# A change to a kernel

A Trainium2 kernel in raw Bass. Each change is traced through the code before it is run; then its result is given, and at the end why.

## The inputs

From the reference program:

~~~python
D_MODEL = 1024
BATCH = 1
SEQ = 1024
DEPTH = 1
DEC_BATCH = 1
DEC_SEQ = 64
PAST_LEN = 512
CHUNK = 64
Q_BLOCK = 128
N_MEM = 256
EPS = 1e-6
BRANCH_W = D_MODEL // 2
N_BRANCH = 3
SB_HEADS = 8
SB_DIM = BRANCH_W // SB_HEADS
SB_W = SB_HEADS * SB_DIM
GLA_HEADS = 4
GLA_DK = 64
GLA_DV = BRANCH_W // GLA_HEADS
GLA_K = GLA_HEADS * GLA_DK
GLA_V = GLA_HEADS * GLA_DV
GLA_RANK = 16
GLA_TAU = 16.0
MEM_HEADS = 4
MEM_DIM = BRANCH_W // MEM_HEADS
MEM_W = MEM_HEADS * MEM_DIM
SPLITS = (SB_W, SB_W, SB_W, GLA_K, GLA_K, GLA_V, GLA_RANK, GLA_V, MEM_W, N_BRANCH * D_MODEL)
IN_W = SB_W * 3 + GLA_K * 2 + GLA_V * 2 + GLA_RANK + MEM_W + N_BRANCH * D_MODEL
N_GROUPS = 4
EXPERTS_PER_GROUP = 8
N_EXPERTS = N_GROUPS * EXPERTS_PER_GROUP
TOP_K = 2
D_EXPERT = D_MODEL // 2
MOE_BLOCK = 128
kernel_name = 'hybrid_stream_sb_gla_hmoe_step'
~~~

The reference program's inputs, by name, type and shape:

~~~text
x_prompt: float32 [1, 1024, 1024]
x_sample: float32 [1, 64, 1024]
mem_prompt: float32 [1, 256, 1024]
cache_sb_k: float32 [1, 1, 512, 8, 64]
cache_sb_v: float32 [1, 1, 512, 8, 64]
state_gla: float32 [1, 1, 4, 64, 128]
cache_mem_k: float32 [1, 1, 256, 4, 128]
cache_mem_v: float32 [1, 1, 256, 4, 128]
norm_mix: float32 [1, 1024]
w_in: float32 [1, 1024, 6672]
w_gla_a2: float32 [1, 16, 256]
b_gla_a: float32 [1, 256]
gla_norm: float32 [1, 512]
norm_mem: float32 [1, 1024]
w_mem_kv: float32 [1, 1024, 1024]
w_branch: float32 [1, 3, 512, 1024]
w_out: float32 [1, 1024, 1024]
norm_ffn: float32 [1, 1024]
w_coarse: float32 [1, 1024, 4]
b_coarse: float32 [1, 4]
w_fine: float32 [1, 4, 1024, 8]
b_fine: float32 [1, 4, 8]
w_e_gate: float32 [1, 32, 1024, 512]
w_e_up: float32 [1, 32, 1024, 512]
w_e_down: float32 [1, 32, 512, 1024]
norm_final: float32 [1024]
~~~

## The kernel

This version passes the check below. Parts that the changes do not touch are left out, as marked.

~~~python
from contextlib import ExitStack
import concourse.bass as bass
from concourse import mybir
F32 = mybir.dt.float32
F32R = mybir.dt.float32r
BF16 = mybir.dt.bfloat16
I32 = mybir.dt.int32
U32 = mybir.dt.uint32
ACT = mybir.ActivationFunctionType
ALU = mybir.AluOpType
AX = mybir.AxisListType
P = 128
D = 1024
KC = D // P
SEQ, DEC = 1024, 64
T = SEQ + DEC
NT = 9
FULL = SEQ // P
# ... lines 19 to 23 left out
BW = 512
# ... lines 25 to 31 left out
OVER = (2 * T) // (MAIN + 1)
SLOTS = (NE + OVER) * P
def rows_of(t):
    return P if t < FULL else DEC
# ... lines 36 to 46 left out
def three_pass(nc, out, parts, opens=True, closes=True):
    for i, (wh, wl, xh, xl) in enumerate(parts):
        nc.tensor.matmul(out, wl, xh, start=(opens and i == 0), stop=False)
        nc.tensor.matmul(out, wh, xl, start=False, stop=False)
        last = nc.tensor.matmul(out, wh, xh, start=False, stop=(closes and i == len(parts) - 1))
    return last
def build(nc, io, stop_after=99):
# ... lines 54 to 58 left out
    htd = nc.dram_tensor("ffn_rows", (T, D), F32).ap()
# ... lines 60 to 62 left out
    def at(name, shape, dt, off):
        uid[0] += 1
        return nc.alloc_sbuf_tensor_at(f"{name}_{uid[0]}", shape, dt, offset=BASE + off)
    BASE = 16512
    TW = T * 4
    XH, XL = 0, KC * TW
    OS = 2 * KC * TW
    OG, OM = OS + 4 * TW, OS + 8 * TW
    RING = OS + 12 * TW
    CON = RING + 9 * 4096
    R2 = CON + 4096
    END = 212800
    xhi = at("xhi", [P, KC, T], F32R, XH)
    xlo = at("xlo", [P, KC, T], F32R, XL)
    o_sb = at("o_sb", [P, 4, T], F32, OS)
    o_gla = at("o_gla", [P, 4, T], F32, OG)
    o_mem = at("o_mem", [P, 4, T], F32, OM)
    ident = at("ident", [P, P], F32, CON)
    below = at("below", [P, P], F32, CON + 512)
    above = at("above", [P, P], F32, CON + 1024)
    ones = at("ones", [P, P], F32, CON + 1536)
    stat = at("stat", [P, 64], F32, CON + 2048)
    nbias = at("nbias", [P, 64], F32, CON + 2304)
    glrT = at("glrT", [P, T], F32, R2)
    R3 = R2 + TW
    def sems(ctx, prefix, names):
        return [ctx.semaphore(f"{prefix}_{n}") for n in names.split()]
    HW = SBH // 2
    kTh = at("kTh", [P, HW, T], F32R, OG)
    kTl = at("kTl", [P, HW, T], F32R, OG + 4 * TW)
    vn = at("vn", [P, NT, BW], F32, OG + 8 * TW)
    Q0 = OG + 8 * TW + 18432
    qh = [at("qh", [P, T], F32R, Q0 + 2 * TW * i) for i in range(2)]
    ql = [at("ql", [P, T], F32R, Q0 + TW + 2 * TW * i) for i in range(2)]
# ... lines 97 to 100 left out
    kn = at("kn", [P, BW], F32, Q0 + 16384)
# ... lines 102 to 105 left out
    xt = at("xt", [P, D], F32, R2 + 8192)
# ... lines 107 to 118 left out
    over = at("over", [P, T - DEC], BF16, SUF0 + 8192)
# ... lines 120 to 124 left out
    neverd = at("neverd", [P, DEC], BF16, CON + 2816)
# ... lines 126 to 138 left out
    for t, (hp, x) in enumerate(rounds):
        first = fill[-1][-1] + 1 if fill else 0
        k = PAST + DEC if x == "d" else (x + 1) * P
# ... lines 142 to 152 left out
    spans = lambda n: [(0, 512), (512, DEC)] if rounds[owner[n]][1] == "d" else (
# ... lines 154 to 162 left out
    with ExitStack() as own, Stage(nc) as ctx:
        zz = [own.enter_context(nc.psum_tensor(f"scores{i}", [P, 1024], F32)) for i in range(2)]
        tb = own.enter_context(nc.psum_tensor("turned", [P, 1024], F32))
        mix = own.enter_context(nc.psum_tensor("mixed", [P, 1024], F32))
        half = lambda t, i: t[:, 512 * i:512 * i + 512]
        def extent(t, f):
            x, i = rounds[t][1], fill[t].index(f)
            if x == "d":
                return (DEC, P) if i else (P, 512)
            return P, 256 * min(2, x + 1 - 2 * i)
        OBK, PQ = half(mix, 0), half(mix, 1)
        ckbank = lambda hp: PQ if hp else half(tb, 1)
        place_in_block = lambda b, g: [1, 2, 0][g] if b == 0 else g
        gain_in, x_in, const, squared, inverted, rooted, normed, xturned, xhigh, xlow, kwh, kwl, vwh, vwl, \
            kprod, vprod, kcopied, vcopied, kturned, khigh, klow, kstored, vstored, masks = sems(
                ctx, "kv", "gain_in x_in const squared inverted rooted normed xturned xhigh xlow kwh kwl vwh vwl kprod vprod "
                "kcopied vcopied kturned khigh klow kstored vstored masks")
        wk_in = sems(ctx, "wk", "0 1 2 3")
        wv_in = sems(ctx, "wv", "0 1 2 3")
        wq_in, ck_in, cv_in, qwh, qwl, qprod, ckturned, pahigh, palow, glrd, qbuilt = sems(
            ctx, "q", "wq_in ck_in cv_in qwh qwl qprod ckturned pahigh palow glrd qbuilt")
        scored, sdone, scanned, tfilled, tcopied, used, ocopied, overlaid = sems(
            ctx, "sb", "scored sdone scanned tfilled tcopied used ocopied overlaid")
        early_in, late_in, last_in, vcol_in, vdiffed, lastdiffed, cvdiffed, vlast, vzeroed = sems(
            ctx, "vd", "early_in late_in last_in vcol_in vdiffed lastdiffed cvdiffed vlast vzeroed")
# ... lines 188 to 197 left out
        def _(sp):
            def x_load(t):
                if t:
                    sp.wait_ge(normed, t)
                sp.dma_start(xt[0:rows_of(t), :], xp[t * P:t * P + P, :] if t < FULL else xs[:, :]).then_inc(x_in, 16)
# ... lines 203 to 205 left out
            def column(x):
                row = vout[x * P + P - 1:x * P + P, :] if x < FULL else vouts[DEC - 1:DEC, :]
                sp.wait_ge(vstored, 16 * x + 16) if x < FULL else sp.wait_ge(vlast, 16)
# ... lines 209 to 215 left out
            def shift(dst, j0, j1, sem):
                sp.dma_start(dst[1:113, :, :], vn[0:112, j0:j1, :]).then_inc(sem, 16)
                sp.dma_start(dst[113:P, :, :], vn[112:P - 1, j0:j1, :]).then_inc(sem, 16)
                i0 = max(j0, 1)
                sp.dma_start(dst[0:1, i0 - j0:, :], vn[P - 1:P, i0 - 1:j1 - 1, :]).then_inc(sem, 16)
# ... lines 221 to 225 left out
            for t in range(NT):
# ... lines 227 to 236 left out
                sp.wait_ge(kcopied, t + 1)
                sp.dma_start(kout[t * P:t * P + P, :] if t < FULL else kouts[:, :], kn[0:r, :]).then_inc(kstored, 16)
# ... lines 239 to 241 left out
                sp.wait_ge(vcopied, t + 1)
                sp.dma_start(vout[t * P:t * P + P, :] if t < FULL else vouts[:, :],
                             vn[0:r, t, :]).then_inc(vstored if t < FULL else vlast, 16)
            last = vsh[1][:, 5, :]
            sp.dma_start(last[1:49, :], vn[0:48, FULL, :]).then_inc(last_in, 16)
            sp.dma_start(last[49:DEC, :], vn[48:DEC - 1, FULL, :]).then_inc(last_in, 16)
# ... lines 248 to 261 left out
            sp.wait_ge(kstored, 16 * NT)
            sp.wait_ge(vstored, 16 * FULL)
# ... lines 264 to 271 left out
        def _(pool):
# ... lines 273 to 286 left out
            pool.wait_ge(masks, 1)
# ... lines 288 to 293 left out
            pool.wait_ge(kcopied, NT)
            pool.drain()
            nc.gpsimd.memset(vsh[0][0:1, 0, :], 0.0).then_inc(vzeroed, 1)
            pool.wait_ge(vprod, NT)
            nc.gpsimd.memset(over[:, 0:T - DEC - P], 0.0)
            nc.gpsimd.memset(cvsh[0:1, 0, :], 0.0)
            pool.drain()
            nc.gpsimd.affine_select(out=over[:, T - DEC - P:T - DEC], in_=ones[:, :], compare_op=ALU.is_ge, fill=0.0,
# ... lines 302 to 306 left out
            nc.gpsimd.tensor_tensor(vn[0:DEC, FULL, :], shifted(FULL)[0:DEC, :], vn[0:DEC, FULL, :],
# ... lines 308 to 311 left out
        def _(pe):
            def turn_x(t):
                r = rows_of(t)
                pe.wait_ge(normed, t + 1)
                for q in range(2):
                    if t:
                        pe.wait_ge(xlow, 2 * t - 1 + q)
                    for k in range(4):
                        kk = 4 * q + k
                        last = nc.tensor.transpose(half(zz[0], q)[:, k * P:k * P + r],
                                                   xn[0:r, kk * P:(kk + 1) * P], ident[0:r, 0:r])
                    last.then_inc(xturned, 1)
            def keep(count):
                for _ in range(count):
                    nc.tensor.transpose(OBK[:, 0:P], ident[:, :], ident[:, :])
            def natural(t, wh, wl, split, bank, copied, prod):
                c0 = min(t * P, T - P)
                pe.wait_ge(xlow, 2 * t + 2)
                if t >= 2:
                    pe.wait_ge(copied, t - 1)
                for k in range(KC):
                    if t == 0 and k % 2 == 0:
                        pe.wait_ge(split, k // 2 + 1)
                    nc.tensor.matmul(bank, xhi[:, k, c0:c0 + P], wl[:, k, :], start=(k == 0), stop=False)
                    nc.tensor.matmul(bank, xlo[:, k, c0:c0 + P], wh[:, k, :], start=False, stop=False)
                    last = nc.tensor.matmul(bank, xhi[:, k, c0:c0 + P], wh[:, k, :], start=False, stop=(k == KC - 1))
                last.then_inc(prod, 1)
            def turn_k(t):
                r = rows_of(t)
                pe.wait_ge(kcopied, t + 1)
                if t:
                    pe.wait_ge(klow, t)
                for hp in range(HW):
                    last = nc.tensor.transpose(OBK[:, hp * P:hp * P + r], kn[0:r, hp * P:(hp + 1) * P], ident[0:r, 0:r])
                last.then_inc(kturned, 1)
# ... lines 347 to 358 left out
            def turn_cache(hp):
# ... lines 360 to 362 left out
                else:
                    pe.wait_ge(vcopied, FULL)
# ... lines 365 to 367 left out
            def score(t):
# ... lines 369 to 376 left out
                for c, (o, w) in enumerate(sp2):
                    end = c == len(sp2) - 1
                    for i in range(3):
                        for u in range(len(unit[t])):
                            if x == "d":
                                q = (qbl, qbh, qbh)[i][:, :]
                                k = ((ckTh, ckTl, ckTh)[i][:, :] if c == 0 else (kTh, kTl, kTh)[i][:, hp, SEQ:T])
# ... lines 384 to 396 left out
            def turn(t, f):
                hp, x = rounds[t]
                bank = half(tb, f % 2)
# ... lines 400 to 403 left out
                if x == "d":
                    src = sfx[unit[t][0]]
# ... lines 406 to 416 left out
            def average(t, f):
                hp, x = rounds[t]
                i = fill[t].index(f)
                src = attT[f % 3]
# ... lines 421 to 463 left out
            pe.wait_ge(masks, 1)
            pe.wait_ge(klow, NT)
            pe.wait_ge(vcopied, NT)
# ... lines 467 to 490 left out
        def _(act):
            def square(t):
# ... lines 493 to 496 left out
                nc.scalar.activation(xn[0:r, :], xt[0:r, :], ACT.Square, scale=D ** -0.5,
# ... lines 498 to 502 left out
            def x_high(t):
                r = rows_of(t)
                for q in range(2):
                    act.wait_ge(xturned, 2 * t + q + 1)
                    nc.scalar.activation(xhi[:, 4 * q:4 * q + 4, t * P:t * P + r], bycol(half(zz[0], q))[:, :, 0:r],
                                         ACT.Copy).then_inc(xhigh, 1)
            def w_high(dst, src, sem, c, done):
                act.wait_ge(sem[c], 16)
                nc.scalar.activation(dst[:, 2 * c:2 * c + 2, :], src[:, 2 * c:2 * c + 2, :], ACT.Copy).then_inc(done, 1)
            def k_copy(t):
                act.wait_ge(kprod, t + 1)
                if t:
                    act.wait_ge(kturned, t)
                    act.wait_ge(kstored, 16 * t)
                src = half(zz[1], t % 2)
                nc.scalar.activation(kn[0:rows_of(t), :], src if t < FULL else src[P - DEC:P, :], ACT.Copy).then_inc(kcopied, 1)
            def k_high(t):
                r = rows_of(t)
                act.wait_ge(kturned, t + 1)
                nc.scalar.activation(kTh[:, :, t * P:t * P + r], bycol(OBK)[:, :, 0:r], ACT.Copy).then_inc(khigh, 1)
            def q_split(b):
                act.wait_ge(wq_in, 16 * b + 16)
                if b:
                    act.wait_ge(qprod, 3 * b)
                nc.scalar.activation(whq[:, :, :], wrq[:, :, :], ACT.Copy).then_inc(qwh, 1)
            def q_high(b, g):
                c0, n = GROUPS[g]
                act.wait_ge(qprod, 3 * b + place_in_block(b, g) + 1)
                if b < HW:
                    if b == 1:
                        act.wait_ge(vdiffed, FULL)
                    last = nc.scalar.activation(qh[b % 2][:, c0:c0 + n], PQ[:, 0:n], ACT.Copy, scale=SBD ** -0.5)
                    if g == 2:
                        if b:
                            act.wait_ge(scored, unit[NP * (b - 1)][-1] + 1)
                        for u in range(2):
                            R = slice(64 * u, 64 * u + 64)
                            last = nc.scalar.activation(qbh[R, R], PQ[R, SEQ - c0:n], ACT.Copy, scale=SBD ** -0.5)
                    last.then_inc(pahigh, 1)
                else:
                    nc.scalar.activation(glrT[:, c0:c0 + n], PQ[:, 0:n], ACT.Copy).then_inc(glrd, 1)
            def c_high(hp):
                act.wait_ge(ckturned, hp + 1)
                nc.scalar.activation(ckTh[:, :], ckbank(hp), ACT.Copy).then_inc(pahigh, 1)
            def view(n, ap):
                return ap.rearrange("p (b c) -> p b c", b=2) if keys[n] > 576 else ap
            def scores_of(n):
                z, k = zz[lane(n)], keys[n]
# ... lines 551 to 557 left out
            def evacuate(t, f):
# ... lines 559 to 562 left out
                nc.scalar.activation(attT[f % 3][0:r, 0:w], half(tb, f % 2)[0:r, 0:w], ACT.Copy).then_inc(tcopied, 1)
# ... lines 564 to 610 left out
        def _(ve):
            def invert(t):
                r = rows_of(t)
                ve.wait_ge(squared, t + 1)
                nc.vector.tensor_scalar(stat[0:r, 1:2], stat[0:r, 0:1], EPS, None, ALU.add)
                ve.drain()
                nc.vector.reciprocal(stat[0:r, 1:2], stat[0:r, 1:2]).then_inc(inverted, 1)
            def norm(t):
                r = rows_of(t)
                ve.wait_ge(rooted, t + 1)
                nc.vector.scalar_tensor_tensor(out=xn[0:r, :], in0=xt[0:r, :], scalar=stat[0:r, 2:3], in1=gmix[0:r, :],
                                               op0=ALU.mult, op1=ALU.mult).then_inc(normed, 1)
            def x_low(t):
                r = rows_of(t)
                for q in range(2):
                    ve.wait_ge(xhigh, 2 * t + q + 1)
                    nc.vector.tensor_tensor(xlo[:, 4 * q:4 * q + 4, t * P:t * P + r], bycol(half(zz[0], q))[:, :, 0:r],
                                            xhi[:, 4 * q:4 * q + 4, t * P:t * P + r].bitcast(F32),
                                            ALU.subtract).then_inc(xlow, 1)
            def w_low(dst, src, hi, c, high, done):
                ve.wait_ge(high, c + 1)
                nc.vector.tensor_tensor(dst[:, 2 * c:2 * c + 2, :], src[:, 2 * c:2 * c + 2, :],
                                        hi[:, 2 * c:2 * c + 2, :].bitcast(F32), ALU.subtract).then_inc(done, 1)
            def v_copy(t):
                ve.wait_ge(vprod, t + 1)
                src = half(tb, t % 2)
                nc.vector.tensor_copy(vn[0:rows_of(t), t, :], src if t < FULL else src[P - DEC:P, :]).then_inc(vcopied, 1)
            def differ(j):
                if j == 0:
                    ve.wait_ge(vzeroed, 1)
                    ve.wait_ge(vstored, 16 * FULL)
                    ve.wait_ge(early_in, 48)
                elif j == 2:
                    ve.wait_ge(late_in, 48)
                nc.vector.tensor_tensor(vn[:, j, :], shifted(j), vn[:, j, :], ALU.subtract).then_inc(vdiffed, 1)
            def k_low(t):
                r = rows_of(t)
                ve.wait_ge(khigh, t + 1)
                nc.vector.tensor_tensor(kTl[:, :, t * P:t * P + r], bycol(OBK)[:, :, 0:r],
                                        kTh[:, :, t * P:t * P + r].bitcast(F32), ALU.subtract).then_inc(klow, 1)
# ... lines 651 to 653 left out
            def q_low(b, g):
                c0, n = GROUPS[g]
                if b < HW:
# ... lines 657 to 660 left out
                    if g == 2:
                        for u in range(2):
                            R = slice(64 * u, 64 * u + 64)
                            last = nc.vector.scalar_tensor_tensor(out=qbl[R, R], in0=PQ[R, SEQ - c0:n], scalar=SBD ** -0.5,
# ... lines 665 to 670 left out
            def scan(n):
# ... lines 672 to 675 left out
                else:
                    if owner[n] == 1:
                        ve.wait_ge(overlaid, 1)
                    cover = over[:, T - DEC - keys[n]:T - DEC][:, ::-1]
                    nc.vector.tensor_tensor_scan(v, v, cover, 1.0, ALU.mult, ALU.max).then_inc(scanned, 1)
            def collect(t):
                hp, x = rounds[t]
                ve.wait_ge(used, fill[t][-1] + 1)
                c0, w = (SEQ, DEC) if x == "d" else (x * P, P)
# ... lines 685 to 687 left out
                nc.vector.tensor_scalar(o_sb[:, hp, c0:c0 + w], OBK[:, 0:w], vcol[:, hp, j:j + 1], None, ALU.add).then_inc(ocopied, 1)
            ve.wait_ge(const, 1)
            nc.vector.tensor_scalar(neverd[0:DEC, :], below[0:DEC, 0:DEC], -1.0, 1e30, ALU.add, ALU.mult)
            nc.vector.tensor_scalar(neverd[DEC:P, :], below[DEC:P, DEC:P], -1.0, 1e30, ALU.add, ALU.mult)
            nc.vector.memset(nbias[:, :], 0.0)
            nc.vector.tensor_copy(identb[:, :], ident[:, :]).then_inc(masks, 1)
# ... lines 694 to 704 left out
                w_low(wlv, wrv, whv, c, vwh, vwl)
            for t in range(NT):
                if t + 1 < NT:
                    x_low(t + 1)
                if t + 2 < NT:
                    invert(t + 2)
                    norm(t + 2)
                if t + 1 == NT:
                    q_low(0, 2)
                    c_low(0)
                v_copy(t)
                k_low(t)
                if t + 2 == NT:
                    q_split(0)
            for j in range(4):
                differ(j)
# ... lines 721 to 755 left out
    la = at("la", [P, T], F32, OM)
    tt = at("tt", [P, T], F32, OM + TW)
    bs = at("bs", [P, T], F32, OM + 2 * TW)
    keep = at("keep", [P, T], F32, OM + 3 * TW)
    qd = at("qd", [P, T], F32, R3)
# ... lines 761 to 793 left out
    with ExitStack() as own, Stage(nc) as ctx:
        pj2, qk, ub, ob = [own.enter_context(nc.psum_tensor(n, [P, 1024], F32)) for n in ("gproj", "gpair", "gupd", "gout")]
        QB = [qk[:, 0:512], qk[:, 512:1024], ub[:, 0:512], ub[:, 512:1024], qk[:, 0:512]]
        TB, VB = ob[:, 0:512], [ob[:, 512:1024], qk[:, 512:1024], ub[:, 0:512]]
        half = lambda t, i: t[:, 512 * i:512 * i + 512]
        both = lambda t: t[:, :].rearrange("p (h c) -> p h c", h=2)
        ctx.held += [w2_in, biases, gains]
        consts, g_in0, g_in1, g_in2, g_high, g_low, projected, drained, ranked, shifted, ln_done, scanned, grown, \
            qd_ready, kd_ready, ke_ready, turned, copied, paired, masked, updated, advanced, attended, squared, summed, logd, \
            rooted, normed, siged, siled, stored, st_in = sems(
# ... lines 804 to 806 left out
        row0, row1, mgain_in, msquared, mrooted, mnormed, mturned, mhigh, mlow, cache_in, scored, peaked, expd, scaled, \
            tturned, tcopied, outed, out_read, mstored = sems(
# ... lines 809 to 891 left out
        def _(pe):
# ... lines 893 to 899 left out
            def unit(j, k0=0, k1=KC):
# ... lines 901 to 903 left out
                wh, wl = (ghi[b % 2], glo[b % 3]) if b else (whq, wlq)
# ... lines 905 to 916 left out
            def turn(p, kind, g):
# ... lines 918 to 928 left out
                src = ke if kind == "k" else vT[(3 * (2 * p + "ab".index(kind)) + g) % 4]
# ... lines 930 to 935 left out
            def pair(p, t):
# ... lines 937 to 1007 left out
            def memory_head(h):
# ... lines 1009 to 1024 left out
                def weigh(g):
                    c0, n = WIDE[g]
                    pe.wait_ge(tcopied, 7 * h + [4, 6, 7][g])
                    src = mn if g < 2 else cm
# ... lines 1029 to 1118 left out
        def _(act):
            nc.scalar.preload_act_table_set("natural_log_exp_and_others")
            def w_high(b):
                act.wait_ge(g_in[b % 3], 16 * ((b - 1) // 3) + 16)
                nc.scalar.activation(ghi[b % 2][:, :, :], graw[b % 3][:, :, :], ACT.Copy).then_inc(g_high, 1)
            def drain(j):
                b, g = units[j]
                kind, i = BLOCKS[b]
                c0, n = (0, NMEM) if kind in ("mk", "mv") else GROUPS[g]
                act.wait_ge(projected, j + 1)
                scale = 1.0
                if kind == "q":
                    if i:
                        act.wait_ge(qd_ready, 1)
                    dst, scale = qr[:, c0:c0 + n], CH ** -0.5
                elif kind == "k":
                    if i:
                        act.wait_ge(turned, 3)
                    dst = ke[:, c0:c0 + n]
                elif kind == "v":
                    vi = 3 * i + g
                    if vi >= 4:
                        act.wait_ge(turned, [3, 12][(vi - 4) // 6] + (vi - 4) % 6 + 1)
                    dst = vT[vi % 4][:, 0:n]
                elif kind == "mq":
                    dst, scale = mqT[:, c0:c0 + n], P ** -0.5
                    act.wait_ge(mnormed, 2)
                elif kind in ("mk", "mv"):
                    dst = (mkT if kind == "mk" else mvT)[:, :]
                elif kind == "gate":
                    dst = sg[g][:, 0:n]
                else:
                    if i < 2:
                        act.wait_ge(qd_ready, 2)
                        act.wait_ge(ke_ready, 2)
                    else:
                        act.wait_ge(siled, i - 1)
                    dst = G[i % 2][:, c0:c0 + n]
                nc.scalar.activation(dst, half(pj2, j % 2)[:, 0:n], ACT.Copy, scale=scale).then_inc(drained, 1)
# ... lines 1158 to 1212 left out
            def memory_high(t):
                for q in range(2):
                    act.wait_ge(mturned, 2 * t + q + 1)
                    nc.scalar.activation(mhi[q][:, :, t * P:(t + 1) * P], fours(QB[2 * t + q]), ACT.Copy).then_inc(mhigh, 1)
            def memory_head(h):
# ... lines 1218 to 1235 left out
                for g, (c0, n) in enumerate(WIDE):
                    act.wait_ge(outed, 3 * h + g + 1)
                    nc.scalar.activation(o_mem[:, h, c0:c0 + n], VB[g][:, 0:n], ACT.Copy).then_inc(out_read, 1)
# ... lines 1239 to 1279 left out
        def _(ve):
# ... lines 1281 to 1314 left out
            def copy(p, kind, g):
# ... lines 1316 to 1321 left out
                dst, src = ken if kind == "k" else gvn, half(ub, e % 2)
# ... lines 1323 to 1334 left out
            def advance(p, t):
# ... lines 1336 to 1340 left out
                for u in range(rows_of(t) // CH):
                    c = 2 * t + u
                    src, dst = (c, c + 1) if c < 16 else (17, 18)
                    ve.drain()
                    nc.vector.scalar_tensor_tensor(out=S[:, dst, :], in0=S[:, src, :], scalar=dec[:, p, c:c + 1],
                                                   in1=half(ub, u)[:, 0:P], op0=ALU.mult, op1=ALU.add).then_inc(advanced, 1)
# ... lines 1347 to 1400 left out
            def memory_head(h):
# ... lines 1402 to 1416 left out
                def turn(q):
                    ve.wait_ge(tturned, 7 * h + 3 + q)
                    n = 2 * P if q < 4 else DEC
                    src = TB.rearrange("p (m c) -> p m c", m=2)[:, :, 0:n]
                    nc.vector.tensor_copy(pT[:, :, 2 * q * P:2 * q * P + n], src).then_inc(tcopied, 1)
# ... lines 1422 to 1487 left out
    psum = [top.enter_context(nc.psum_tensor(f"bank{i}", [P, 512], F32)) for i in range(8)]
    PA, PB, TB, Z0, Z1, A0, A1, OB = psum
    mixT = at("mixT", [P, KC, T], F32, R2)
# ... lines 1491 to 1496 left out
    ohi = at("ohi", [P, 4, T], F32R, RING + 16384)
    olo = [at("olo", [P, 4, T], F32R, OS + 4 * TW * n) for n in range(3)]
# ... lines 1499 to 1504 left out
    sgx = [at("sgx", [P, 384], F32, off) for off in extra]
    nil = at("nil", [P, 256], F32, o5 + 12800)
    gate_of = lambda i, g: sg[g] if i <= LEAD else sgx[3 * (i - LEAD - 1) + g]
    wor = [at("wor", [P, D], F32, off + 4096 * k) for off in (OS, 16384) for k in range(4)]
    wol = [at("wol", [P, D], F32R, off + 4096 * k) for off in (OS, 16384) for k in range(4)]
    woh = [at("woh", [P, D], F32R, off + 4096 * k) for off in (OS + 16384, 0) for k in range(4)]
    tile_h = [at("tile_h", [P, KC, P], F32R, off) for off in (57344, RING + 16384)]
    tile_l = [at("tile_l", [P, KC, P], F32R, off) for off in (61440, RING + 20480)]
    xt = [at("xt", [P, D], F32, RING + 8192 + 4096 * i) for i in range(2)]
    gb = at("gb", [P, D], F32, RING + 24576)
    nrow = [at("nrow", [P, D], F32, o5 + 4096 * i) for i in range(2)]
    nT = at("nT", [P, KC, P], F32, o5 + 8192)
    hlast = at("hlast", [P, KC, P], F32, 65536)
    hrow = lambda n, rows: hlast[0:rows, :, :] if n == FULL else mixT[0:rows, :, n * P:n * P + P]
    wide = lambda ap: ap.rearrange("p (k c) -> p k c", c=P)
    wr = at("wr", [P, KC, NG + NE], F32, SM)
# ... lines 1521 to 1560 left out
    pair = at("pair", [P, NT, 2], F32, f + 3168)
# ... lines 1562 to 1566 left out
    which = [at("which", [P, 2, P], F32, OS + 49152 + 1024 * i) for i in range(2)]
# ... lines 1568 to 1574 left out
    RAW, HI = 8, 6
# ... lines 1576 to 1607 left out
    with Stage(nc) as ctx:
        g_in0, g_in1, b_in0, b_in1, g_high, g_low, b_high, b_low, o_high, o_low, projected, gated, branched, weighed, \
            merged, cleared = sems(ctx, "mx", "g_in0 g_in1 b_in0 b_in1 g_high g_low b_high b_low o_high o_low projected "
                                   "gated branched weighed merged cleared")
        wo_in = sems(ctx, "wo", "0 1 2 3 4 5 6 7")
        router_in, gain_in, wo_high, wo_low, x0, x1, thigh, tlow, mixed, hdone, sq_done, rooted, ndone, hturned, ncopied, \
            logged, picked, ranked, taken, placed, listed, filled, consts, kept0, kept1, expd, counted, found, again, halved, offset, gained, lastcopied = sems(
# ... lines 1615 to 1617 left out
        named, f0, f1, xturned, xhigh, xlow, used, high, lowed, silued, multiplied, gturned, hhigh, hlow, emptied, s0, s1, lefthalf, halfout, \
            *loaded = sems(ctx, "x", "named f0 f1 xturned xhigh xlow used high lowed silued multiplied gturned hhigh hlow "
                           "emptied s0 s1 lefthalf halfout " + " ".join(f"l{i}" for i in range(RAW)))
        more_t, more_in, more_g, more_u, more_d, more_turned, more_copied, more_hidden, more_silued, more_mult, more_hturned, \
            more_hcopied, more_down, more_read, more_out, passed = sems(
# ... lines 1623 to 1628 left out
        hbanks = [[PA, PB], [Z0, Z1]]
# ... lines 1630 to 1649 left out
        def _(sp):
# ... lines 1651 to 1671 left out
            for t in range(2):
                sp.dma_start(xt[t][:, :], xp[t * P:t * P + P, :]).then_inc(x_in[t], 16)
# ... lines 1674 to 1677 left out
            for t in range(2, NT):
                sp.wait_ge(sq_done, t - 1)
                sp.dma_start(xt[t % 2][0:rows_of(t), :], xp[t * P:t * P + P, :] if t < FULL else xs[:, :]).then_inc(x_in[t % 2], 16)
# ... lines 1681 to 1753 left out
        def _(pe):
# ... lines 1755 to 1774 left out
            def project(n, half, k0, k1):
                u, rows = n % 2, rows_of(n)
# ... lines 1777 to 1780 left out
                    elif n == 1:
                        pe.wait_ge(weighed, 3 * STEPS)
                if k0 == 0 and n >= 2:
                    pe.wait_ge(hdone, 2 * n - 3 + half)
                out, c = hbanks[u][half][0:rows, :], slice(half * 512, half * 512 + 512)
# ... lines 1786 to 1791 stand in the diff
                if k1 == KC:
                    last.then_inc(mixed, 1)
            def turn(n, parts=(0, 1)):
                rows = rows_of(n)
                for q in parts:
                    pe.wait_ge(hdone, 2 * n + (1 + q if n == FULL else 2))
# ... lines 1798 to 1801 left out
                    for k in range(4):
                        last = nc.tensor.transpose([A0, A1][q][:, k * P:k * P + rows], hrow(n, rows)[:, 4 * q + k, :],
                                                   ident[0:rows, 0:rows])
                    last.then_inc(hturned, 1)
            def route(n, k0=0, k1=KC):
                rows = rows_of(n)
# ... lines 1808 to 1811 left out
                for k in range(k0, k1):
# ... lines 1813 to 1816 left out
                    last = nc.tensor.matmul(OB[0:rows, 0:NG + NE], nT[:, k, 0:rows], wr[:, k, :],
# ... lines 1818 to 1820 left out
            def count(n):
                rows = rows_of(n)
                pe.wait_ge(picked, n + 1)
                nc.tensor.matmul(OB[0:rows, 64:64 + NE], above[0:rows, 0:rows], oht[0:rows, :], start=True, stop=False)
                nc.tensor.matmul(OB[0:rows, 64:64 + NE], ones[:, 0:rows], ohs[:, :], start=False, stop=True).then_inc(ranked, 1)
# ... lines 1826 to 1828 left out
            def enlist(n):
                rows = rows_of(n)
                pe.wait_ge(placed, n + 1)
                for k in range(2):
                    last = nc.tensor.matmul(TB[:, 0:NE], which[n % 2][0:rows, k, :], tokoh[n % 2][0:rows, k, :],
# ... lines 1834 to 1887 left out
            def up(n, kind, bank):
                if n:
                    pe.wait_ge(silued if kind == "g" else multiplied, n)
                for h in range(2):
# ... lines 1892 to 1894 left out
                    wh, wl = fours(hig[q % HI]), fours(low[q % RAW])
# ... lines 1896 to 1909 left out
            def down(n, h0=0, h1=2):
# ... lines 1911 to 1913 left out
                for h in range(h0, h1):
                    q = place["d", n, h]
                    pe.wait_ge(lowed, q + 1)
                    wh, wl = twos(hig[q % HI]), twos(low[q % RAW])
                    for c in range(2):
                        bank, cols = ([Z0, Z1] if n < NE - 1 else [PA, PB])[c], slice(c * 512, c * 512 + 512)
# ... lines 1920 to 1974 left out
        def _(act):
            def w_high(i):
                u = i % 2
                act.wait_ge(g_in[u], 16 * (i // 2))
                nc.scalar.activation(ghi[u][:, :, :], graw[u][:, :, :], ACT.Copy).then_inc(g_high, 1)
            def wb_high(i):
                u = i % 2
                act.wait_ge(b_in[u], 16 * (i // 2) + 16)
                nc.scalar.activation(bhi[u][:, :, :], braw[u][:, :, :], ACT.Copy).then_inc(b_high, 1)
            def o_split(n):
                if n:
                    act.wait_ge(branched, 3 * KC * n)
                for c in range(4):
                    nc.scalar.activation(ohi[:, c, :], branch[n][:, c, :], ACT.Copy).then_inc(o_high, 1)
            def sigmoid(i):
                for g, (c0, m) in enumerate(GROUPS):
# ... lines 1991 to 1994 left out
                    src = gbanks[g] if i else sg[g]
                    nc.scalar.activation(gate_of(i, g)[:, 0:m], src[:, 0:m], ACT.Sigmoid).then_inc(gated, 1)
            def wo_split(k):
                act.wait_ge(wo_in[k], 16)
                nc.scalar.activation(woh[k][:, :], wor[k][:, :], ACT.Copy).then_inc(wo_high, 1)
            def tile_high(n):
                u, rows = n % 2, rows_of(n)
# ... lines 2002 to 2006 left out
                nc.scalar.activation(tile_h[u][:, :, 0:rows], mixT[:, :, n * P:n * P + rows], ACT.Copy).then_inc(thigh, 1)
            def norm(n):
                u, R = n % 2, slice(0, rows_of(n))
                act.wait_ge(hdone, 2 * n + 2)
# ... lines 2011 to 2016 left out
            def half_square():
                act.wait_ge(hdone, 2 * FULL + 1)
                nc.scalar.activation(wide(xt[0][0:DEC, 0:512]), hlast[0:DEC, 0:4, :], ACT.Square, scale=D ** -0.5,
                                     accum_out=partial[0:DEC, :]).then_inc(halved, 1)
            def norm_last():
                R = slice(0, DEC)
                act.wait_ge(hdone, 2 * NT)
# ... lines 2024 to 2032 left out
                nc.scalar.activation(nrow[0][R, :], nrow[0][R, :], ACT.Copy, scale=rms[R, FULL:NT]).then_inc(ndone, 1)
            def n_copy(n):
                rows = rows_of(n)
                for q in range(2 if n < FULL else 1):
# ... lines 2037 to 2041 left out
                    nc.scalar.activation(nT[:, 4 * q:4 * q + 4, 0:rows],
                                         [A0, A1][q][:, :].rearrange("p (k t) -> p k t", k=4)[:, :, 0:rows],
                                         ACT.Copy).then_inc(ncopied, 1)
            def split_high(q):
# ... lines 2046 to 2054 left out
                nc.scalar.activation(hig[q % HI][:, :], raw[q % RAW][:, :], ACT.Copy).then_inc(high, 1)
# ... lines 2056 to 2104 left out
            def x_high(n):
                for q in range(2):
                    act.wait_ge(xturned, 2 * n + q + 1)
                    nc.scalar.activation(xeh[n % 2][:, 4 * q:4 * q + 4, :].rearrange("p a b -> p (a b)"),
                                         [A0, A1][q][:, :], ACT.Copy).then_inc(xhigh, 1)
# ... lines 2110 to 2114 left out
            def h_high(n):
                act.wait_ge(gturned, n + 1)
                nc.scalar.activation(hth[n % 2][:, :, :].rearrange("p a b -> p (a b)"), TB[:, :], ACT.Copy).then_inc(hhigh, 1)
# ... lines 2118 to 2126 left out
            def last_out():
# ... lines 2128 to 2130 left out
                nc.scalar.activation(ye[n % 2][:, 0:512], PA[:, :], ACT.Copy).then_inc(halfout, 1)
# ... lines 2132 to 2134 left out
                nc.scalar.activation(ye[n % 2][:, 512:D], PB[:, :], ACT.Copy).then_inc(emptied, 1)
# ... lines 2136 to 2162 left out
            def body(b, e):
# ... lines 2164 to 2166 left out
                for half in range(2):
                    last = nc.scalar.activation(yex[:, half * 512:half * 512 + 512], [Z0, Z1][half][:, :], ACT.Copy)
# ... lines 2169 to 2178 left out
        def _(ve):
# ... lines 2180 to 2194 left out
            def weigh(i, g):
# ... lines 2196 to 2199 left out
                mix, b, s = mixT[:, d, c0:c0 + m], bbanks[g][:, 0:m], gate_of(i, g)[:, 0:m]
# ... lines 2201 to 2203 left out
                else:
                    t = tm[(3 * i + g) % 2][:, 0:m]
                    nc.vector.tensor_tensor(t, s, b, ALU.mult).then_inc(weighed, 1)
                    ve.drain()
                    nc.vector.tensor_tensor(mix, mix, t, ALU.add).then_inc(merged, 1)
            def wo_split(k):
                ve.wait_ge(wo_high, k + 1)
                nc.vector.tensor_tensor(wol[k][:, :], wor[k][:, :], woh[k][:, :].bitcast(F32), ALU.subtract).then_inc(wo_low, 1)
# ... lines 2212 to 2218 stand in the diff
                if half == 0:
# ... lines 2220 to 2228 stand in the diff
                if n >= 2:
                    ve.wait_ge(kept[u], 16 * (n // 2))
                nc.vector.scalar_tensor_tensor(out=wide(nrow[u][R, :]), in0=hrow(n, rows_of(n)), scalar=rms[R, n:n + 1],
                                               in1=wide(gb[R, :]), op0=ALU.mult, op1=ALU.mult).then_inc(ndone, 1)
            def add_eps():
                ve.wait_ge(halved, 1)
                nc.vector.tensor_scalar(partial[0:DEC, :], partial[0:DEC, :], EPS, None, ALU.add).then_inc(offset, 1)
            def last_gain(half):
                R, c = slice(0, DEC), slice(half * 512, half * 512 + 512)
                if half == 0:
                    ve.wait_ge(kept[0], 16 * 4)
                nc.vector.tensor_tensor(wide(nrow[0][R, c]), hlast[R, 4 * half:4 * half + 4, :], wide(gb[R, c]),
                                        ALU.mult).then_inc(gained, 1)
            def last_copy():
                ve.wait_ge(hturned, 2 * NT)
                ve.wait_ge(logged, FULL)
                nc.vector.tensor_copy(nT[:, 4:KC, 0:DEC], A1[:, :].rearrange("p (k t) -> p k t", k=4)[:, :, 0:DEC]).then_inc(lastcopied, 1)
            def choose(n):
                R, rows = slice(0, rows_of(n)), rows_of(n)
                ve.wait_ge(logged, n + 1)
                ve.wait_ge(rooted, n + 1)
                nc.vector.scalar_tensor_tensor(out=lgc[R, 0:NG], in0=OB[R, 0:NG], scalar=rms[R, n:n + 1], in1=br[R, 0:NG],
                                               op0=ALU.mult, op1=ALU.add)
                nc.vector.scalar_tensor_tensor(out=lgf[R, :], in0=OB[R, NG:NG + NE], scalar=rms[R, n:n + 1], in1=br[R, NG:],
                                               op0=ALU.mult, op1=ALU.add)
# ... lines 2254 to 2263 left out
                nc.vector.tensor_tensor(lgm[R, :].rearrange("p (g e) -> p g e", g=NG),
                                        lgf[R, :].rearrange("p (g e) -> p g e", g=NG),
                                        pen[R, :].unsqueeze(2).to_broadcast([rows, NG, EPG]), ALU.add)
# ... lines 2267 to 2277 left out
                nc.vector.tensor_tensor(oht[R, :], oh[R, 0, n, :], oh[R, 1, n, :], ALU.add).then_inc(picked, 1)
# ... lines 2279 to 2281 left out
            def take(n):
                R, rows = slice(0, rows_of(n)), rows_of(n)
# ... lines 2284 to 2286 left out
                nc.vector.tensor_tensor(ohs[R, :], ohs[R, :], oht[R, :], ALU.add).then_inc(taken, 1)
# ... lines 2288 to 2463 left out
    with Stage(nc) as ctx:
        g_in, summed, rooted, finished, stored, *ys_ = sems(
# ... lines 2466 to 2496 left out
        def _(ve):
            def add(t):
# ... lines 2499 to 2503 left out
                nc.vector.scalar_tensor_tensor(out=ya[t][0:r, :], in0=yb[t][0:r, :], scalar=wts[0:r, t, 1:2],
                                               in1=ya[t][0:r, :], op0=ALU.mult, op1=ALU.add).then_inc(summed, 1)
# ... lines 2506 to 2538 left out
~~~

## The check

Each version is built for the chip and then run in the instruction-level simulator with its race detector on. The run must end, and the outputs must be finite and agree with the reference within bounds. A version can fail by a data race, a semaphore race, a deadlock, NaN or inf, wrong values, a read of memory that it has not written, or a refusal by the build. The simulator fills memory that was never written with NaN and refuses most reads of bytes that still belong to an earlier tile. The race detector takes semaphore waits and drains, with what follows from them, as order. Queue order serves between TensorE's matmuls and transposes, except in the row-tile case below; on another engine it does not order a compute instruction's write after an earlier compute instruction's read, whatever the distance. It also counts as data races, when nothing orders them, two engines on one PSUM bank and 32-partition quadrant, reads included; two matmuls from different row tiles of one tiling mode into one bank and quadrant; and two Pool instructions in which different Q7 cores both read or both write the same 16 partitions, the cores being counted from each operand's start partition. A wait on an engine's compute instruction covers its earlier compute instructions. Most reads of SBUF or PSUM bytes last written under another tensor's name are refused, padding included.

## Change 1, to the kernel above

~~~diff
--- before.py
+++ after.py
@@ -1786,6 +1786,11 @@
                 for k in range(k0, k1):
                     if n == 0 and half == 0:
                         pe.wait_ge(wo_low, k + 1)
+                    if n == FULL:
+                        pair, out = tile_h[u][:, k, 0:2 * DEC], hbanks[u][half][:, :]
+                        nc.tensor.matmul(out, pair, wol[k][:, c], start=(k == 0), stop=False)
+                        last = nc.tensor.matmul(out, pair, woh[k][:, c], start=False, stop=(k == KC - 1))
+                        continue
                     nc.tensor.matmul(out, tile_l[u][:, k, 0:rows], woh[k][:, c], start=(k == 0), stop=False)
                     nc.tensor.matmul(out, tile_h[u][:, k, 0:rows], wol[k][:, c], start=False, stop=False)
                     last = nc.tensor.matmul(out, tile_h[u][:, k, 0:rows], woh[k][:, c], start=False, stop=(k == KC - 1))
@@ -2212,7 +2217,8 @@
             def tile_low(n):
                 u, rows = n % 2, rows_of(n)
                 ve.wait_ge(thigh, n + 1)
-                nc.vector.tensor_tensor(tile_l[u][:, :, 0:rows], mixT[:, :, n * P:n * P + rows],
+                into = tile_h[u][:, :, DEC:2 * DEC] if n == FULL else tile_l[u][:, :, 0:rows]
+                nc.vector.tensor_tensor(into, mixT[:, :, n * P:n * P + rows],
                                         tile_h[u][:, :, 0:rows].bitcast(F32), ALU.subtract).then_inc(tlow, 1)
             def residual(n, half):
                 u, R = n % 2, slice(0, rows_of(n))
@@ -2220,9 +2226,13 @@
                     ve.wait_ge(x_in[u], 16 * (n // 2) + 16)
                     ve.wait_ge(tlow, n + 1)
                 ve.wait_ge(mixed, 2 * n + half + 1)
-                nc.vector.tensor_tensor(hrow(n, rows_of(n))[:, 4 * half:4 * half + 4, :],
-                                        wide(xt[u][R, half * 512:half * 512 + 512]),
-                                        wide(hbanks[u][half][R, :]), ALU.add).then_inc(hdone, 1)
+                rows = hrow(n, rows_of(n))[:, 4 * half:4 * half + 4, :]
+                last = nc.vector.tensor_tensor(rows, wide(xt[u][R, half * 512:half * 512 + 512]),
+                                               wide(hbanks[u][half][R, :]), ALU.add)
+                if n == FULL:
+                    ve.drain()
+                    last = nc.vector.tensor_tensor(rows, rows, wide(hbanks[u][half][DEC:P, :]), ALU.add)
+                last.then_inc(hdone, 1)
             def norm(n):
                 u, R = n % 2, slice(0, rows_of(n))
                 ve.wait_ge(rooted, n + 1)
~~~

### Trace

1. The hunks, in order.
- Hunk 1, `project`: for `n == FULL` (8) the three matmuls per k become two. The stationary operand is `tile_h[u][:, k, 0:2 * DEC]` (128 columns) and the output is the whole of `hbanks[u][half]`, then `continue`. It touches PA/PB, `tile_h[0]`, `wol`, `woh`; names `pair`, `out`, `last`.
- Hunk 2, `tile_low`: for n = 8 the low part goes to `tile_h[0][:, :, 64:128]` rather than `tile_l[0][:, :, 0:64]`. Semaphores `thigh` and `tlow` are unchanged.
- Hunk 3, `residual`: the sum is kept as `last`; for n = 8 a drain and a second add from `hbanks[u][half][DEC:P, :]` follow; `hdone` is incremented by the final instruction.

2. Arithmetic of hunk 1. At n = 8, u = 0. Stationary columns 0..63 hold high parts of the 64 decode rows and columns 64..127 hold low parts, if hunk 2 puts them there. With output partition m taken from stationary column m, PA partitions 0..63 collect h·wl + h·wh over k, and partitions 64..127 collect l·wl + l·wh. Their sum is the old three products plus l·wl, a tiny term that moves the result toward the exact product. Both halves of the sum are needed, and the second add in hunk 3 supplies the lower one. The values agree.

3. Accumulation flags. For k = 0 the first matmul has `start=(k == 0)` true, the second has `start=False`. For k = 4 both are False. For k = 7 the second has `stop=(k == KC - 1)` true. The start covers 128 output partitions, so four quadrants of the 2 KiB bank are cleared and overwritten; every later matmul writes the same 128 × 512 region. No partition is accumulated without having been started. If `project` is called in k pieces, `start` still depends on absolute k, so only the first piece opens the group.

4. Legality of the matmul. The stationary is F32R [128, 128], the moving is F32R [128, 512] (`c` is a 512-wide slice), the output is F32 with 512 columns, exactly one bank. Tiles n < 8 already use these sizes. `hbanks[u][half][:, :]` starts at partition 0. Nothing here is illegal.

5. Names. Does assigning `pair` in `project` break another use? `pair = at("pair", ...)` belongs to the outer function; assigning inside `project` makes a local there only, and the other printed lines of `project` do not use it. `out` is rebound after `out, c = ...`, and `c` stays a slice. `last` is set in the branch, so `last.then_inc(mixed, 1)` attaches to the final matmul of k = 7. `mixed` keeps one increment per half: 17 and 18 for n = 8.

6. Reuse of PSUM partitions 64..127. They were last filled at n = 6, where rows is 128. The wait is `pe.wait_ge(hdone, 2 * n - 3 + half)`: 13 for half 0 and 14 for half 1. `residual(6, 0)` raises `hdone` to 13 and `residual(6, 1)` to 14, and each reads all 128 partitions of its bank. The newly used quadrants are therefore released by the very same wait. While Vector reads PA for half 0, TensorE may write PB, another bank; while it works on n = 7 it writes Z0/Z1.

7. Hunk 2's write. `into` is [128, 8, 64] F32R; the first input is `mixT[:, :, 1024:1088]`, [128, 8, 64]; the second is `tile_h[0][:, :, 0:64]` bitcast. Output and input share the tensor but columns 64..127 and 0..63 do not meet, so no in-place overlap arises. Both SBUF inputs start at partition 0. `tile_l[0]` was already F32R written by this same kind of instruction, so rounding is the same.

8. Is that write ordered after the last reads of those bytes? They are the n = 6 matmuls reading `tile_h[0][:, k, 0:128]`. Vector waits `thigh` ≥ 9, met by `tile_high(8)` on ScalarE, which overwrites columns 0..63 of the same buffer that the same matmuls read. Its wait stands in the left-out lines 2002 to 2006. A matmul reads all 128 columns at once, so whatever wait frees columns 0..63 frees 64..127 too, and Vector inherits it through `thigh`. The dependency has the same strength as the old overwrite of `tile_l[0]`.

9. Is the read by TensorE ordered after the Vector write? The wait at the start of `project` is in lines 1777 to 1780, left out. Before the change the first matmul of a tile read `tile_l`, so it had to wait for `tlow` n + 1 before k = 0. The new first matmul reads bytes written by the very instruction that increments `tlow`, so that wait also covers the moved data; the high part is covered through `thigh`. No printed line moves it.

10. Address check. `tile_h[0]` is 57344..61439, `tile_l[0]` 61440..65535, and `hlast` 65536..69631, with OS = 69632. Tile 8's stationary reads stay within 512 bytes per k of a 4096-byte tensor. All 128 columns were last written under the name `tile_h`: ScalarE for 0..63, Vector for 64..127. Nothing reads an old name or unwritten bytes. Leaving `tile_l[0]` unwritten for n = 8 matters to no printed reader, as only the bypassed matmuls used it.

11. Hunk 3 shapes. `hrow(8, 64)` is `hlast[0:64, :, :]`, sliced to [64, 4, 128]. `wide` of xt [64, 512] gives [64, 4, 128], and `wide(PA[64:128, :])` gives [64, 4, 128]. For n < 8 the expression is the former one and `last.then_inc(hdone, 1)` restores the increment.

12. Operands of the added add. `rows` is SBUF at partition 0, the other input PSUM at partition 64, the output SBUF at partition 0. Could unequal start quadrants hang or be refused? In the Trainium skill's "VectorE: DVE Perf Modes" both the hang condition and the back end's refusal concern two SBUF inputs; here there is one. One tensor input comes from PSUM, which is the maximum allowed. Crossing from partition 64 to 0 already occurs in `v_copy` with `src[P - DEC:P, :]`.

13. Order inside Vector. The first add writes `hlast`, the second reads and rewrites it. `ve.drain()` between them orders read after write and write after write. `hdone` then fires from the second, so `half_square` (waits 17), `turn` (17, 18) and `norm_last` (18) see the completed sum. `half_square` writes `xt[0]` columns 0..511 after 17, when the read of those columns has ended; half 1 reads 512..1023. Later users of PA/PB gated by `hdone` are held until the final PSUM read.

14. Weighing. No count, bank or byte range is found at odds. The riskiest access is the TensorE read of `tile_h[0][:, k, 64:128]`, closed by `tlow`, whose increment still rides on the instruction that writes it, with the PE wait itself unprinted. Next is the split-partition add, closed by having a single SBUF input and by the drain. The forecast is a pass.

Verdict before the run: it passes the check (chance of passing: 90 in 100).

### Result

The version passed the check. It also gave the right result on a Trainium2 chip.

## Why change 1 passed

A near version was refused by the build:

~~~text
AssertionError: matmul: the stationary operand (lhsT) lowers to [[17408, 128], [8704, 2], [1, 64]], which must be a [K, M] pattern with exactly one free dimension (got 3 dims including the partition dim); slice or rearrange lhsT so its free dims merge (the compiler back end: "RHS AP can only have one free dimension")
  line 312, in build: @block.tensor
  line 461, in _: K(t)
  line 458, in <lambda>: K = lambda t: natural(t, whk, wlk, kwl, half(zz[1], t % 2), kcopied, kprod)
  line 338, in natural: nc.tensor.matmul(bank, pair, wl[:, k, :], start=(k == 0), stop=False)
~~~

From that version to this one (the hunks that bear on the fault; 5 others are left out):

~~~diff
--- before.py
+++ after.py
@@ -75,5 +75,4 @@
     xhi = at("xhi", [P, KC, T], F32R, XH)
     xlo = at("xlo", [P, KC, T], F32R, XL)
-    xpair = at("xpair", [P, 2, KC, T], F32R, XH)
     o_sb = at("o_sb", [P, 4, T], F32, OS)
     o_gla = at("o_gla", [P, 4, T], F32, OG)
@@ -334,9 +333,4 @@
                     if t == 0 and k % 2 == 0:
                         pe.wait_ge(split, k // 2 + 1)
-                    if t == FULL:
-                        pair = xpair[:, :, k, SEQ:T]
-                        nc.tensor.matmul(bank, pair, wl[:, k, :], start=(k == 0), stop=False)
-                        last = nc.tensor.matmul(bank, pair, wh[:, k, :], start=False, stop=(k == KC - 1))
-                        continue
                     nc.tensor.matmul(bank, xhi[:, k, c0:c0 + P], wl[:, k, :], start=(k == 0), stop=False)
                     nc.tensor.matmul(bank, xlo[:, k, c0:c0 + P], wh[:, k, :], start=False, stop=False)
@@ -1527,5 +1511,4 @@
     tile_h = [at("tile_h", [P, KC, P], F32R, off) for off in (57344, RING + 16384)]
     tile_l = [at("tile_l", [P, KC, P], F32R, off) for off in (61440, RING + 20480)]
-    tile_pair = at("tile_pair", [P, 2, KC, P], F32R, 57344)
     xt = [at("xt", [P, D], F32, RING + 8192 + 4096 * i) for i in range(2)]
     gb = at("gb", [P, D], F32, RING + 24576)
@@ -1805,5 +1788,5 @@
                         pe.wait_ge(wo_low, k + 1)
                     if n == FULL:
-                        pair, out = tile_pair[:, :, k, 0:DEC], hbanks[u][half][:, :]
+                        pair, out = tile_h[u][:, k, 0:2 * DEC], hbanks[u][half][:, :]
                         nc.tensor.matmul(out, pair, wol[k][:, c], start=(k == 0), stop=False)
                         last = nc.tensor.matmul(out, pair, woh[k][:, c], start=False, stop=(k == KC - 1))
@@ -2235,5 +2218,6 @@
                 u, rows = n % 2, rows_of(n)
                 ve.wait_ge(thigh, n + 1)
-                nc.vector.tensor_tensor(tile_l[u][:, :, 0:rows], mixT[:, :, n * P:n * P + rows],
+                into = tile_h[u][:, :, DEC:2 * DEC] if n == FULL else tile_l[u][:, :, 0:rows]
+                nc.vector.tensor_tensor(into, mixT[:, :, n * P:n * P + rows],
                                         tile_h[u][:, :, 0:rows].bitcast(F32), ALU.subtract).then_inc(tlow, 1)
             def residual(n, half):
~~~

Change 1 needs high and low parts side by side as one stationary operand, and the shape of that operand was the easiest thing to break. The near version gave `natural` the slice `xpair[:, :, k, SEQ:T]`. The message prints how it lowered: `[[17408, 128], [8704, 2], [1, 64]]`. The step 8704 is KC × T = 8 × 1088, so the two 64-column blocks do not merge. The rule comes from the message: lhsT must have exactly one free dimension.

The near `project` sliced `tile_pair[:, :, k, 0:DEC]` in the same way. By its shape that would be two blocks with a step of 1024 elements; the build stopped before it, so this is not run.

Here `tile_low` writes the low part to `tile_h[u][:, :, DEC:2 * DEC]`, next to the high part. `tile_h[u][:, k, 0:2 * DEC]` is therefore 128 adjacent columns, one free dimension with step 1.

The rest holds as well. `start=(k == 0)` opens all 128 output partitions. The wait on `hdone`, 13 and 14 for tile 8, follows the reads of all 128 partitions by tile 6. The second add takes `hbanks[u][half][DEC:P, :]` after `ve.drain()`, and only it raises `hdone`. The products are the former three plus low × low.

The trace in hindsight. The forecast was right. Steps 2, 6 and 13 carry the result: both halves are summed, the waits of 13 and 14 free partitions 64 to 127, and `hdone` rises after the second add. Step 4 gave the stationary operand as [128, 128] but did not ask whether its free part is a single dimension, the point on which the near version was refused; the recount gives 128 columns of step 1, so its finding stands. Steps 8 and 9 rested on left-out waits for `tile_high` and at the head of `project`. The run settles that those waits suffice under the race detector, and that the build takes the add with PSUM at partition 64 and output at 0. The chip run gave the right result separately.

To carry over. When two operands are packed into one stationary matmul operand, work out the step between the packed blocks in elements: as the message puts it, the free dims must merge into exactly one free dimension, as they do here, where the blocks lie next to each other. Then check that the lower output partitions are started, freed and added.
